# A change to a kernel

A Trainium2 kernel in raw Bass. Each change is traced through the code before it is run; then its result is given, and at the end why.

## The inputs

From the reference program:

~~~python
D_MODEL = 1024
BATCH = 1
SEQ = 512
DEPTH = 2
GDN_HEADS = 4
GDN_DK = 128
GDN_DV = 128
GDN_CONV = 4
GDN_CHUNK = 64
RWKV_HEADS = 8
RWKV_N = 64
RWKV_DECAY_LORA = 64
RWKV_AAA_LORA = 64
RWKV_GATE_LORA = 128
RWKV_LN_EPS = 64e-5
NSA_HEADS = 16
NSA_GROUPS = 2
NSA_HD = 64
CMP_LEN = 32
CMP_STRIDE = 16
CMP_HIDDEN = 256
SEL_BLOCK = 64
SEL_TOPN = 16
WINDOW = 512
NSA_QBLOCK = 64
ROPE_THETA = 500000.0
ROPE_DIM = NSA_HD // 4
D_FF = 4 * D_MODEL
NORM_EPS = 1e-6
GDN_QK_W = GDN_HEADS * GDN_DK
GDN_V_W = GDN_HEADS * GDN_DV
GDN_CONV_W = 2 * GDN_QK_W + GDN_V_W
GDN_W = GDN_CONV_W + GDN_V_W + 2 * GDN_HEADS
RWKV_W = RWKV_HEADS * RWKV_N
RWKV_IN_W = 3 * RWKV_W + RWKV_DECAY_LORA + RWKV_AAA_LORA + RWKV_GATE_LORA
AB_IN_W = GDN_W + RWKV_IN_W
AB_OUT_W = GDN_V_W + RWKV_W
NSA_KV_W = NSA_GROUPS * NSA_HD
NSA_IN_W = NSA_HEADS * NSA_HD + 6 * NSA_KV_W + 3 * NSA_HEADS
NSA_OUT_W = NSA_HEADS * NSA_HD
N_EVEN = (DEPTH + 1) // 2
N_ODD = DEPTH // 2
~~~

The reference program's inputs, by name, type and shape:

~~~text
x: float32 [1, 512, 1024]
positions: int32 [1, 512]
norm_mix_pre: float32 [2, 1024]
norm_mix_post: float32 [2, 1024]
norm_ffn_pre: float32 [2, 1024]
norm_ffn_post: float32 [2, 1024]
w_ffn_up: float32 [2, 1024, 4096]
w_ffn_down: float32 [2, 4096, 1024]
ab_w_in: float32 [1, 1024, 3848]
ab_w_out: float32 [1, 1024, 1024]
gdn_conv: float32 [1, 4, 1536]
gdn_a_log: float32 [1, 4]
gdn_dt_bias: float32 [1, 4]
gdn_norm: float32 [1, 128]
rwkv_mu: float32 [1, 1792]
rwkv_w0: float32 [1, 512]
rwkv_w2: float32 [1, 64, 512]
rwkv_a0: float32 [1, 512]
rwkv_a2: float32 [1, 64, 512]
rwkv_g2: float32 [1, 128, 512]
rwkv_k_k: float32 [1, 512]
rwkv_k_a: float32 [1, 512]
rwkv_r_k: float32 [1, 8, 64]
rwkv_ln_w: float32 [1, 512]
rwkv_ln_b: float32 [1, 512]
nsa_w_in: float32 [1, 1024, 1840]
nsa_w_out: float32 [1, 1024, 1024]
nsa_pe_k: float32 [1, 32, 64]
nsa_w1_k: float32 [1, 2048, 256]
nsa_w2_k: float32 [1, 256, 64]
nsa_pe_v: float32 [1, 32, 64]
nsa_w1_v: float32 [1, 2048, 256]
nsa_w2_v: float32 [1, 256, 64]
~~~

## The kernel

This version passes the check below. Parts that the changes do not touch are left out, as marked.

~~~python
from contextlib import ExitStack
import numpy as np
import concourse.bass as bass
from concourse import mybir
F32 = mybir.dt.float32
F32R = mybir.dt.float32r
I32 = mybir.dt.int32
ALU = mybir.AluOpType
ACT = mybir.ActivationFunctionType
AX = mybir.AxisListType
P = 128
T = 512
NT = T // P
D = 1024
KD = D // P
FF = 4096
NF = FF // P
RING = 4
# ... lines 19 to 23 left out
QH, KG, HD = 16, 2, 64
HPG = QH // KG
NCMP = 32
HALF = 8
# ... lines 28 to 30 left out
C_OUT0 = 32
C_MLP0 = 40
C_IN1 = 104
C_CMP = 120
C_OUT1 = 128
C_MLP1 = 136
N_CHUNK = 200
def columns(parts):
    at, off = 0, {}
    for name, n in parts:
        off[name] = (at, at + n)
# ... lines 42 to 46 left out
C_OFF, C_N = columns(CONST_PARTS)
# ... lines 48 to 55 left out
        lo, hi = C_OFF[name]
# ... lines 57 to 63 left out
    half = (r < 64).astype(np.float32)
# ... lines 65 to 82 left out
        self.e, self.sem, self.base, self.n = eng, sem, 0, 0
    def link(self, ins):
        ins.then_inc(self.sem, 1)
        self.n += 1
        self.e.wait_ge(self.sem, self.base + self.n)
    def sig(self, ins, sem, value):
        ins.then_inc(sem, 1)
        self.e.wait_ge(sem, value)
# ... lines 91 to 98 left out
def program(nc, wstream, x, pos, params, consts, rows, out):
    with ExitStack() as ctx:
        sems = {}
        def sem(name):
            if name not in sems:
                sems[name] = ctx.enter_context(nc.semaphore(name))
            return sems[name]
        def sb(name, shape, dt=F32, c=ctx):
            return c.enter_context(nc.sbuf_tensor(name, shape, dt))
        bank = [ctx.enter_context(nc.psum_tensor(f"bank{i}", [P, 512], F32)) for i in range(8)]
        ring = sb("ring", [P, RING, D])
# ... lines 110 to 118 left out
        spare_act = sb("spare_act", [P, 1])
        st = sb("st", [P, 64])
        def C(name):
            return con[:, C_OFF[name][0]:C_OFF[name][1]]
        def PR(name):
            return par[:, P_OFF[name][0]:P_OFF[name][1]]
        ident, ones, incl, bones = C("ident"), C("ones"), C("incl"), C("bones")
        eps = C("eps")[:, 0:1]
# ... lines 127 to 129 left out
        def dense(c, tag):
            return [sb(f"{n}{tag}", [P, k, w], F32R, c=c) for n, k, w in
                    (("uh", KD, T), ("ul", KD, T), ("wh", RING, D), ("wl", RING, D))]
# ... lines 133 to 157 left out
        S = sb("S", [P, GH, P], c=l0t)
# ... lines 159 to 180 left out
        HF = NF // 2
# ... lines 182 to 194 left out
        DM = [uh_m, ul_m, wh_m, wl_m]
        DD = [uh_m, ul_m] + [x[:, :, :].rearrange("p (a b) t -> p a (b t)", a=RING) for x in (uh_m, ul_m)]
        ml.close()
# ... lines 198 to 203 stand in the diff
        def stored(c):
            b = SLOT[c] if c < NTB else None
# ... lines 206 to 208 left out
        def stream(sp):
            def load(c):
                sp.dma_start(slot(c), wstream[stored(c)]).then_inc(slot_sems[c], 16)
            for i in range(NT):
                sp.dma_start(xres[:, i, :], x_d[:, i, :]).then_inc(sem(f"x_in{i}"), 16)
            load(0)
            load(1)
            sp.dma_start(par[:, 0:P_EARLY], params[:, 0:P_EARLY]).then_inc(sem("par_early"), 16)
            load(2)
            sp.dma_start(par[:, P_EARLY:], params[:, P_EARLY:]).then_inc(sem("par_loaded"), 16)
            sp.dma_start(con[:, C_EARLY:], consts[:, C_EARLY:]).then_inc(sem("con_loaded"), 16)
            load(3)
            first = C_OUT0 // RING - 1
            def refill(it, c, base):
                sp.wait_ge(sem("w_lo"), it * RING + (base + c + 1))
                sp.dma_start(slot(c), wstream[bass.ds(it * RING + (base + RING + c), 1)].rearrange("a p d -> (a p) d")).then_inc(slot_sems[c], 16)
            for c in range(RING, C_OUT0):
# ... lines 226 to 234 stand in the diff
                a.e.wait_ge(sem("w_used"), it * per + c + 1)
            a.sig(a.e.activation(dn[2][:, c % RING, :], slot(c), ACT.Copy), sem("w_hi"), it * per + c + 1)
        def used(eng, c, it=0, per=0):
            eng.wait_ge(sem("w_used"), it * per + (c + 1 + RING))
        def split_lo(v, dn, c, it=0, per=0):
            v.e.wait_ge(sem("w_hi"), it * per + c + 1)
            v.sig(v.e.tensor_tensor(dn[3][:, c % RING, :], slot(c), dn[2][:, c % RING, :].bitcast(F32), ALU.subtract), sem("w_lo"), it * per + c + 1)
        def weights(pe, c, it=0, per=0):
            pe.wait_ge(sem("w_lo"), it * per + c + 1)
        def mm3(pe, out, lh, ll, rh, rl, start, stop):
            pe.matmul(out, lh, rh, start=start, stop=False)
            pe.matmul(out, lh, rl, start=False, stop=False)
            return pe.matmul(out, ll, rh, start=False, stop=stop)
# ... lines 248 to 257 left out
        def norm_act(a, dn, ut):
            def high(i):
                a.e.wait_ge(sem("turned"), i + 1)
                for h in range(2):
                    hi, _, src = turned(dn, i, h)
                    a.sig(a.e.activation(hi, src, ACT.Copy), sem("high_done"), 2 * i + h + 1)
# ... lines 264 to 272 left out
        def norm_dve(v, dn, ut, row):
            def low(i):
                for h in range(2):
                    hi, lo, src = turned(dn, i, h)
# ... lines 277 to 293 left out
        def half(h):
# ... lines 295 to 299 left out
        def turn_tile(pe, n, i):
            if n == 1 and i >= 2:
                pe.wait_ge(sem("u_low"), 4 * n + i - 1)
            for h in range(2):
                pe.wait_ge(sem("u_new"), 8 * n + 2 * i + h + 1)
                for q in range(4):
                    ins = pe.transpose(bank[TURN_BANK[n][i] + h][:, q * P:(q + 1) * P], ffo[:, i, (4 * h + q) * P:(4 * h + q + 1) * P], ident)
                ins.then_inc(sem("n_turned"), 1)
# ... lines 308 to 344 left out
                v.link(ins) if h == 0 else v.sig(ins, sem("u_low"), 4 * n + i + 1)
# ... lines 346 to 424 left out
                pe.wait_ge(sem("shifted"), 1)
# ... lines 426 to 495 left out
                ins.then_inc(sem("w_used"), 1)
# ... lines 497 to 509 left out
                    ins.then_inc(sem("w_used"), 1)
            return z_products
        def pass_over(pe, c):
            pe.wait_ge(slot_sems[c % RING], 16 * (c // RING + 1))
            pe.wait_ge(sem("w_lo"), c)
            for nm in ("w_hi", "w_lo"):
                pe.sem_inc(sem(nm), 1)
# ... lines 517 to 631 left out
                    e.wait_ge(sem("shifted"), j - 1)
# ... lines 633 to 640 left out
                e.wait_ge(sem("shifted"), MIXED.index(KK0 + b) + 1)
# ... lines 642 to 679 left out
                    e.wait_ge(sem("shifted"), 1)
# ... lines 681 to 684 left out
                    e.wait_ge(sem("shifted"), 2)
# ... lines 686 to 716 left out
        def b4(i):
            return bank[i][:, :].rearrange("p (h c) -> p h c", h=4)
# ... lines 719 to 761 left out
                    e.wait_ge(sem("aux_loaded"), 16)
# ... lines 763 to 848 left out
            def turn_k(n):
                pe.wait_ge(sem("cum_read"), 2 * n + 1)
                turn(5, lambda q: fT[:, KB + q, tcol(n)])
# ... lines 852 to 1027 left out
            pe.sem_inc(sem("w_used"), 1)
# ... lines 1029 to 1165 left out
            e.dma_start(rowbuf[:, :], rows[4:5, :].to_broadcast([P, D])).then_inc(sem("aux_loaded"), 16)
# ... lines 1167 to 1207 left out
            e.dma_start(xres[:, :, :], x_d).then_inc(sem("aux_loaded"), 16)
# ... lines 1209 to 1418 left out
            a.sig(a.e.activation(o_weights(k)[0], slot(c), ACT.Copy), sem("w_hi"), c + 1)
        def weight_lo(v, first, k):
            c = first + k
            v.e.wait_ge(sem("w_hi"), c + 1)
            hi, lo = o_weights(k)
            v.sig(v.e.tensor_tensor(lo, slot(c), hi.bitcast(F32), ALU.subtract), sem("w_lo"), c + 1)
        def oproj_pe(pe, first, n, turn_o=None):
# ... lines 1426 to 1455 left out
                product(3, 1, k).then_inc(sem("w_used"), 1)
# ... lines 1457 to 1495 left out
                e.wait_ge(sem("aux_loaded"), 32)
# ... lines 1497 to 1531 left out
        J = HF // 2
# ... lines 1533 to 1548 left out
                    pe.wait_ge(sem("u_low"), 8 * c + 3)
# ... lines 1550 to 1554 left out
                    pe.wait_ge(sem("u_low"), 8 * c + 4)
                    for s in range(4):
                        up(s, 0, 3 * P, T).then_inc(sem("w_used"), 1)
# ... lines 1558 to 1563 left out
                    up(s, it, 0, T).then_inc(sem("w_used"), 1)
# ... lines 1565 to 1573 left out
                    ins.then_inc(sem("w_used"), 1)
# ... lines 1575 to 1583 left out
                        ins.then_inc(sem("w_used"), 1)
# ... lines 1585 to 1595 left out
                    ins.then_inc(sem("w_used"), 1)
# ... lines 1597 to 1644 left out
        def mlp_dve(v, first, c):
# ... lines 1646 to 1676 left out
            def scale(i):
                r = ffo[:, i, half(1)]
                d_ready(e, first, c, i)
                v.sig(e.tensor_tensor(r, bank[i][:, :], r, ALU.add), sem("right_sum"), 4 * c + i + 1)
# ... lines 1681 to 1706 left out
        l1 = ExitStack()
        KVW = 2 * HD
        QW = QH * HD
        l1p = ExitStack()
        D1 = [sb(n, [P, KD, T], F32R, c=l1p) for n in ("uh1", "ul1")] + DM[2:]
        l1p.close()
        qT = sb("qT", [P, QH, T], F32R, c=l1)
        f1 = sb("f1", [P, NT, QW + 6 * KVW + 3 * QH], c=l1)
        posi = sb("posi", [P, NT + 1], I32, c=l1)
# ... lines 1716 to 1750 stand in the diff
        rsc = sb("rsc", [P, 2, NT], c=l1c)
        om = sb("om", [P, 2, NT, HD], c=l1c)
        l1c.close()
        l1.close()
# ... lines 1755 to 1802 stand in the diff
                v.link(e.tensor_tensor(ang[:, :, m, :], posf[:, :].unsqueeze(2).to_broadcast([P, NT + 1, HALF]),
                                       C("ifreq").unsqueeze(1).to_broadcast([P, NT + 1, HALF]), ALU.mult))
                v.link(e.tensor_scalar(rnd[:, :, m, :], ang[:, :, m, :], float(1 / (2 * np.pi)), 0.25 * m, ALU.mult, ALU.add))
            v.link(e.tensor_scalar(rnd[:, :, :, :], rnd[:, :, :, :], ROUND, None, ALU.add))
            v.link(e.tensor_scalar(rnd[:, :, :, :], rnd[:, :, :, :], ROUND, None, ALU.subtract))
            for part in TWO_PI:
# ... lines 1809 to 1970 stand in the diff
        def cmp_pe(pe, g):
            if 1 <= g < 9:
# ... lines 1973 to 2000 left out
        def cmp_act(a, g):
            e = a.e
            if g in (11, 13):
                k = (g - 11) // 2
                e.wait_ge(sem("cs_sub"), k + 1)
                e.activation(sc_c[:, 2 * k:2 * k + 2], sc_c[:, 2 * k:2 * k + 2], ACT.Exp).then_inc(sem("cs_exp"), 1)
            if g - 1 in PC_AT:
                i = PC_AT[g - 1]
                e.wait_ge(sem("pc_turned"), i + 1)
                e.activation(pcT[:, i, :, :], b4(CB), ACT.Copy).then_inc(sem("pcT_done"), 1)
        def cmp_dve(v, g):
# ... lines 2012 to 2014 left out
            two = lambda k: slice(2 * k, 2 * k + 2)
# ... lines 2016 to 2061 left out
        def att_pool(g):
            e = g.e
            e.memset(yat[:, :, :], 0.0)
            e.memset(vx[:, :, :, :, HD:], 1.0)
            for b, v0 in enumerate((VS, VW)):
                ins = e.tensor_copy(vx[:, :, b, :, 0:HD], f1[:, :, v0:v0 + KVW].rearrange("p k (g d) -> p k g d", d=HD))
            ins.then_inc(sem("v_in"), 1)
# ... lines 2069 to 2124 left out
        def att_act(a):
            e = a.e
            def exps(g, i):
                w = (i + 1) * P
                e.wait_ge(sem("s_max"), NT * g + max(i, 1) + 1)
                e.activation(pb[:, i, 0:w], s_of(i), ACT.Exp, bias=nmax[:, g % 2, i:i + 1]).then_inc(sem("p_sb"), 1)
            for i in range(NT):
                exps(0, i)
            for g in range(NG):
                cmp_act(a, g)
                turned_out(e, g, 1)
                turned_out(e, g, 2)
                for i in range(NT):
                    if i == 2:
                        turned_out(e, g, 3)
                    if g + 1 < NG:
                        exps(g + 1, i)
        def att_dve(v):
# ... lines 2143 to 2146 left out
            def combine(g):
# ... lines 2148 to 2154 left out
                e.tensor_tensor(om[:, b], o[:, :, 0:HD], w.unsqueeze(2).to_broadcast([P, NT, HD]), ALU.mult).then_inc(sem("combined"), 1)
# ... lines 2156 to 2172 left out
        def yturn_pe(pe):
            for i in range(NT):
                for k in range(KD):
                    ins = pe.transpose(bank[2 * i + k // 4][:, (k % 4) * P:(k % 4 + 1) * P], yat[:, i, k * P:(k + 1) * P], ident)
                ins.then_inc(sem("turned"), 1)
        def yturn_act(a):
            for i in range(NT):
                a.e.wait_ge(sem("turned"), 12 + i + 1)
                for h in range(2):
                    hi, _, src = turned(DM, i, h)
                    a.sig(a.e.activation(hi, src, ACT.Copy), sem("high_done"), 16 + 2 * i + h + 1)
        def yturn_dve(v):
            for i in range(NT):
                for h in range(2):
                    v.e.wait_ge(sem("high_done"), 16 + 2 * i + h + 1)
                    hi, lo, src = turned(DM, i, h)
                    v.link(v.e.tensor_tensor(lo, src, hi.bitcast(F32), ALU.subtract))
        block = ctx.enter_context(nc.Block())
        @block.sync
        def _(sp):
            stream(sp)
        @block.gpsimd
        def _(pool):
            g = Chain(pool, sem("pool_chain"))
            g.link(pool.memset(spare[:, :], 0.0))
            g.link(pool.memset(fT[:, :, 0:PAD], 0.0))
# ... lines 2199 to 2210 stand in the diff
            pe.wait_ge(sem("con_early"), 16)
            norm_pe0(pe)
            meet(pe, 1)
            z_products = proj0_pe(pe)
            turn_o = chunk_pe(pe, z_products)
            oproj_pe(pe, C_OUT0, 0, turn_o)
# ... lines 2217 to 2228 stand in the diff
        def _(act):
            a = Chain(act, sem("act_chain"))
# ... lines 2231 to 2237 left out
            row_in(act, 1)
            pre_in(act, 2, prerow)
# ... lines 2240 to 2251 stand in the diff
            for i in range(NT):
                act.wait_ge(sem("x_new"), 24 + 2 * i + 2)
# ... lines 2254 to 2256 left out
        def _(dve):
# ... lines 2258 to 2261 left out
            chunk_dve(v)
            oproj_dve(v, 0, C_OUT0)
# ... lines 2264 to 2275 stand in the diff
    k, n = w.shape[0] // P, w.shape[1] // cols
    a = w.reshape(k // kper, kper, P, n, cols).transpose(3, 0, 2, 1, 4)
    return a.reshape(n * (k // kper), P, kper * cols)
def kernel(**inputs):
# ... lines 2280 to 2292 left out
    gates = nq[:, 1792:1840].reshape(D, KG, HPG, 3).transpose(0, 3, 2, 1).reshape(D, 48)
# ... lines 2294 to 2299 left out
    half = FF // 2
# ... lines 2301 to 2324 left out
    pos = _np.concatenate([p.reshape(NT, P).T, _np.concatenate([pc, pc, pc, pc])[:, None]], 1)
# ... lines 2326 to 2335 left out
~~~

## The check

Each version is built for the chip and then run in the instruction-level simulator with its race detector on. The run must end, and the outputs must be finite and agree with the reference within bounds. A version can fail by a data race, a semaphore race, a deadlock, NaN or inf, wrong values, a read of memory that it has not written, or a refusal by the build. The simulator fills memory that was never written with NaN and refuses most reads of bytes that still belong to an earlier tile. The race detector takes semaphore waits and drains, with what follows from them, as order. Queue order serves between TensorE's matmuls and transposes, except in the row-tile case below; on another engine it does not order a compute instruction's write after an earlier compute instruction's read, whatever the distance. It also counts as data races, when nothing orders them, two engines on one PSUM bank and 32-partition quadrant, reads included; two matmuls from different row tiles of one tiling mode into one bank and quadrant; and two Pool instructions in which different Q7 cores both read or both write the same 16 partitions, the cores being counted from each operand's start partition. A wait on an engine's compute instruction covers its earlier compute instructions. Most reads of SBUF or PSUM bytes last written under another tensor's name are refused, padding included.

## Change 1, to the kernel above

~~~diff
--- before.py
+++ after.py
@@ -198,6 +198,8 @@
         def meet(eng, n):
             eng.drain().then_inc(sem("stage_done"), 1)
             eng.wait_ge(sem("stage_done"), 4 * n)
+        GROUPS1 = (2, 3, 0, 1)
+        ORDER1 = [("in", d) for d in range(8)] + [x for j in range(8) for x in (("in", 8 + j), ("cmp", j))]
         slot_sems = [sem(f"w_loaded{s}") for s in range(RING)]
         def slot(c):
             return ring[:, c % RING, :]
@@ -226,9 +228,23 @@
                 sp.wait_ge(sem("w_lo"), c - RING + 1)
                 sp.dma_start(slot(c), wstream[stored(c)]).then_inc(slot_sems[c % RING], 16)
             sp.wait_ge(sem("yr_ready"), NT - 1)
-            with sp.Fori(0, N_CHUNK // RING - 1 - first) as it:
+            with sp.Fori(0, (C_IN1 - C_OUT0) // RING) as it:
                 for c in range(RING):
                     refill(it, c, first * RING)
+            for o in range(C_OUT1 - C_IN1):
+                c, last = C_IN1 + o, o - RING
+                if last < 0:
+                    sp.wait_ge(sem("w_lo"), C_IN1 + last + 1)
+                elif ORDER1[last][0] == "in":
+                    sp.wait_ge(sem("w_lo"), C_IN1 + ORDER1[last][1] + 1)
+                else:
+                    sp.wait_ge(sem("w_used"), RING + C_IN1 + last + 1)
+                kind, j = ORDER1[o]
+                at = C_IN1 + 4 * GROUPS1[j // 4] + j % 4 if kind == "in" else C_CMP + j
+                sp.dma_start(slot(c), wstream[at]).then_inc(slot_sems[c % RING], 16)
+            with sp.Fori(0, (N_CHUNK - C_OUT1) // RING) as it:
+                for c in range(RING):
+                    refill(it, c, C_OUT1 - RING)
         def split_hi(a, dn, c, it=0, per=0, reused=True):
             a.e.wait_ge(slot_sems[c % RING], it * (16 * per // RING) + 16 * (c // RING + 1))
             if reused:
@@ -1716,35 +1732,32 @@
         posf = sb("posf", [P, NT + 1], c=l1)
         ang = sb("ang", [P, NT + 1, 2, HALF], c=l1)
         rnd = sb("rnd", [P, NT + 1, 2, HALF], c=l1)
+        msk = sb("msk", [P, 2, P], F32R, c=l1)
+        kcT = sb("kcT", [P, 2, 2 * NCMP], F32R, c=l1)
+        gat = sb("gat", [P, QH, 2, NT], c=l1)
+        csn = sb("csn", [P, NT + 1, 2, HALF], c=l1)
+        sb("gap3", [P, 64], c=l1)
+        pb = sb("pb", [P, NT, T], c=l1)
+        sc_c = sb("sc_c", [P, NT, QH, NCMP], c=l1)
+        yat = sb("yat", [P, NT, QW], c=l1)
         kH = sb("kH", [P, 2, KG, T], F32R, c=l1)
         kL = sb("kL", [P, 2, KG, T], F32R, c=l1)
-        msk = sb("msk", [P, 2, P], F32R, c=l1)
-        l1y = ExitStack()
-        dupq = sb("dupq", [P, 2, QH, 2, HD], c=l1y)
-        l1y.close()
-        yat = sb("yat", [P, NT, QW], c=l1)
-        kcT = sb("kcT", [P, 2, 2 * NCMP], F32R, c=l1)
         vcb = sb("vcb", [P, KG, 4, HD], c=l1)
-        gat = sb("gat", [P, QH, 2, NT], c=l1)
-        csn = sb("csn", [P, NT + 1, 2, HALF], c=l1)
         l1a = ExitStack()
-        rot = sb("rot", [P, 4, NT, QH * HALF], c=l1a)
-        dup = sb("dup", [P, 2, KG, NT, 2, HD], c=l1a)
+        rot = sb("rot", [P, 4, NT, QH // 2 * HALF], c=l1a)
         X2 = sb("X2", [P, 2, KG, T + 32], c=l1a)
         XP = sb("XP", [P, 2, 16, KG, NCMP], c=l1a)
-        hc = sb("hc", [2 * NCMP, 2, 256], c=l1a)
         hcT = sb("hcT", [P, 4, 2 * NCMP], c=l1a)
         hrep = sb("hrep", [P, 2, KG, 4, NCMP], c=l1a)
         kcs = sb("kcs", [2 * NCMP, HD], c=l1a)
         kcp = sb("kcp", [2 * NCMP, 2, HD], c=l1a)
         vcr = sb("vcr", [P, KG, HD], c=l1a)
+        dq = sb("dq", [P, NT, QH // 2, 2, HD], c=l1a)
         l1a.close()
-        sc_c = sb("sc_c", [P, NT, QH, NCMP], c=l1)
         pc = sb("pc", [P, NT, KG, HPG, NCMP], c=l1)
         pcT = sb("pcT", [P, NT, 4, P], c=l1)
         cst = sb("cst", [P, 4, NT, QH], c=l1)
         l1c = ExitStack()
-        pb = sb("pb", [P, NT, T], c=l1c)
         pT = sb("pT", [P, 2, P * NT * (NT + 1) // 2], c=l1c)
         vx = sb("vx", [P, NT, 2, KG, HD + 1], c=l1c)
         nmax = sb("nmax", [P, 2, NT], c=l1c)
@@ -1755,48 +1768,256 @@
         KC, VC, KS, VS, KW, VW = (QW + i * KVW for i in range(6))
         GT = QW + 6 * KVW
         GROUP_W = [512, 512, 512, GT + 3 * QH - 1536]
+        def chunk1(d):
+            return C_IN1 + (d if d < 8 else 2 * d - 8)
+        def split1_hi(a, d):
+            c = chunk1(d)
+            a.e.wait_ge(slot_sems[c % RING], 16 * (c // RING + 1))
+            used(a.e, chunk1(d - 4))
+            a.sig(a.e.activation(D1[2][:, d % 4, :], slot(c), ACT.Copy), sem("w_hi"), C_IN1 + d + 1)
+        def split1_lo(v, d):
+            v.e.wait_ge(sem("w_hi"), C_IN1 + d + 1)
+            v.sig(v.e.tensor_tensor(D1[3][:, d % 4, :], slot(chunk1(d)), D1[2][:, d % 4, :].bitcast(F32), ALU.subtract), sem("w_lo"), C_IN1 + d + 1)
+        def columns_of(pos):
+            gr = GROUPS1[pos]
+            return gr * 512, GROUP_W[gr]
+        def dup_c(m):
+            return dq[:, m // 2, 4 * (m % 2):4 * (m % 2) + 4]
+        def dup_k(n):
+            return dq[:, 2 + n // 2, 4 * (n % 2):4 * (n % 2) + 4]
+        def dup_q(e, hf, i):
+            src = f1[:, i, hf * 512:hf * 512 + 512].rearrange("p (h d) -> p h d", d=HD).unsqueeze(2).to_broadcast([P, QH // 2, 2, HD])
+            return e.tensor_copy(dq[:, i], src) if hf == 0 else e.activation(dq[:, i], src, ACT.Copy)
+        K_BANK = (5, 6, 7, 5)
+        Q_BANK = lambda t: 2 + t % 6
         def proj1_pe(pe):
             uh, ul, wh, wl = D1
-            for gr in range(4):
-                if gr >= 2:
-                    pe.wait_ge(sem("f1_even"), 2 * (gr - 1))
-                    pe.wait_ge(sem("f1_odd"), 2 * (gr - 1))
-                for tiles in ((0, 1, 2), (3,)) if gr == 0 else (range(NT),):
-                    if gr == 0:
-                        pe.wait_ge(sem("u_low"), 4 + tiles[-1] + 1)
-                    for c in range(4):
-                        ch = C_IN1 + 4 * gr + c
-                        weights(pe, ch)
-                        for kk in range(2):
-                            k, w = 2 * c + kk, GROUP_W[gr]
-                            ws = slice(kk * 512, kk * 512 + w)
-                            for i in tiles:
-                                t = slice(i * P, (i + 1) * P)
-                                ins = mm3(pe, bank[(gr % 2) * 4 + i][:, 0:w], uh[:, k, t], ul[:, k, t], wh[:, ch % RING, ws], wl[:, ch % RING, ws], k == 0, k == KD - 1)
-                        if gr == 0 and c == 2 and 0 in tiles:
-                            turn_tile(pe, 1, 3)
-                        if tiles[-1] == NT - 1:
-                            ins.then_inc(sem("w_used"), 1)
-        def proj1_out(ch, odd):
-            split = split_hi if odd else split_lo
-            for gr in range(4):
-                for c in range(4 * gr, 4 * gr + 4):
-                    if 4 <= c + 2 < 16:
-                        split(ch, D1, C_IN1 + c + 2)
-                used(ch.e, C_IN1 + 4 * gr + 3)
-                for m, i in enumerate((1, 3) if odd else (0, 2)):
-                    w = GROUP_W[gr]
-                    dst, src = f1[:, i, gr * 512:gr * 512 + w], bank[(gr % 2) * 4 + i][:, 0:w]
-                    ins = ch.e.activation(dst, src, ACT.Copy) if odd else ch.e.tensor_copy(dst, src)
-                    ch.sig(ins, sem("f1_odd" if odd else "f1_even"), 2 * gr + m + 1)
-        def proj1_act(a):
-            a.e.dma_start(posi[:, :], pos).then_inc(sem("aux_loaded"), 16)
-            proj1_out(a, True)
+            def dense(d, tiles):
+                pos, c = d // 4, d % 4
+                w = columns_of(pos)[1]
+                pe.wait_ge(sem("w_lo"), C_IN1 + d + 1)
+                for kk in range(2):
+                    k, ws = 2 * c + kk, slice(kk * 512, kk * 512 + w)
+                    for i in tiles:
+                        if k == 0 and pos == 2:
+                            pe.wait_ge(sem("x2_done"), i + 1)
+                        if k == 0 and pos == 3:
+                            if i == 0:
+                                pe.wait_ge(sem("hc_done"), 1)
+                            else:
+                                pe.wait_ge(sem("q_lo"), (0, 4, 2, 3)[i])
+                        t = slice(i * P, (i + 1) * P)
+                        ins = mm3(pe, bank[(pos % 2) * 4 + i][:, 0:w], uh[:, k, t], ul[:, k, t], wh[:, c, ws], wl[:, c, ws], k == 0, k == KD - 1)
+                if NT - 1 in tiles:
+                    ins.then_inc(sem("w_used"), 1)
+            def in_f1(pos):
+                pe.wait_ge(sem("f1_even"), 2 * pos + 2)
+                pe.wait_ge(sem("f1_odd"), 2 * pos + 2)
+            def twice(b, q, src):
+                return pe.transpose(bank[b][:, q * P:(q + 1) * P], src.rearrange("p a d -> p (a d)"), ident)
+            def turn_c(m):
+                for i in range(NT):
+                    ins = twice(m, i, dup_c(m)[:, i])
+                ins.then_inc(sem("c_turned"), 1)
+            def turn_k(n):
+                pe.wait_ge(sem("dup_done"), n + 1)
+                if n == 3:
+                    pe.wait_ge(sem("q_lo"), 1)
+                for i in range(NT):
+                    ins = twice(K_BANK[n], i, dup_k(n)[:, i])
+                ins.then_inc(sem("q_turned"), 1)
+            def turn_q(t):
+                if t // 4 % 2 == 0:
+                    pe.wait_ge(sem("dupq_done"), 4 * (t // 8) + t % 4 + 1)
+                if t == 2:
+                    in_f1(3)
+                if t >= 6:
+                    pe.wait_ge(sem("q_lo"), 4 + t - 5)
+                for q in range(4):
+                    ins = twice(Q_BANK(t), q, dq[:, t % 4, 4 * (t // 4 % 2) + q])
+                ins.then_inc(sem("q_turned"), 1)
+            def compress(j):
+                c, kv = C_IN1 + 9 + 2 * j, j // 4
+                if j % 4 == 0:
+                    pe.wait_ge(sem("xp_done"), kv + 1)
+                pe.wait_ge(slot_sems[c % RING], 16 * (c // RING + 1))
+                for q in range(4):
+                    lp = 4 * (j % 4) + q
+                    for m in range(2):
+                        w = q * 256 + m * P
+                        ins = pe.matmul(bank[0 if kv else 4][:, m * 64:(m + 1) * 64], ring[:, c % RING, w:w + P], XP[:, kv, lp].rearrange("p g n -> p (g n)"),
+                                        start=(lp == 0 and m == 0), stop=(lp == 15 and m == 1))
+                ins.then_inc(sem("w_used"), 1)
+            for tiles in ((0, 1, 2), (3,)):
+                pe.wait_ge(sem("u_low"), 4 + tiles[-1] + 1)
+                for d in range(4):
+                    dense(d, tiles)
+                    if d == 2 and 0 in tiles:
+                        turn_tile(pe, 1, 3)
+            for d in range(4, 8):
+                dense(d, range(NT))
+                if d == 4:
+                    in_f1(0)
+                    turn_c(0)
+                    turn_c(1)
+                elif d == 5:
+                    turn_c(2)
+                    turn_c(3)
+            for d in range(8, 12):
+                dense(d, range(NT))
+                if d == 8:
+                    in_f1(1)
+                compress(d - 8)
+                if d == 9:
+                    turn_k(0)
+                    turn_k(1)
+                    turn_k(2)
+                if d == 10:
+                    turn_k(3)
+            for d in range(12, 16):
+                dense(d, (1, 2, 3, 0) if d == 12 else range(NT))
+                if d == 12:
+                    in_f1(2)
+                compress(d - 8)
+                if d == 13:
+                    for m in range(2):
+                        ins = pe.matmul(bank[1][0:64, 0:64], hcT[:, m, :], PR("w2k")[:, m * 64:(m + 1) * 64], start=(m == 0), stop=(m == 1))
+                    ins.then_inc(sem("cmp_turned"), 1)
+                if d == 14:
+                    pe.wait_ge(sem("cmp_copied"), 1)
+                    pe.transpose(bank[1][:, 0:64], kcp[:, :, :].rearrange("p a d -> p (a d)"), ident[0:64, 0:64]).then_inc(sem("cmp_turned"), 1)
+            pe.wait_ge(sem("w_lo"), C_IN1 + 16)
+            pe.sem_inc(sem("w_hi"), C_OUT1 - C_CMP)
+            pe.sem_inc(sem("w_lo"), C_OUT1 - C_CMP)
+            for t in range(16):
+                turn_q(t)
+                if t == 10:
+                    pe.wait_ge(sem("cmp_copied"), 3)
+                    for gr in range(KG):
+                        for m in range(2):
+                            ins = pe.matmul(bank[1][:, gr * 64:(gr + 1) * 64], hrep[:, m, gr].rearrange("p j n -> p (j n)"), PR("w2v")[:, m * 64:(m + 1) * 64],
+                                            start=(m == 0), stop=(m == 1))
+                    ins.then_inc(sem("cmp_turned"), 1)
         TWO_PI = (6.28125, 0.0019350051879882812, 3.019916050561733e-07)
         ROUND = 12582912.0
+        def f1_out(ch, pos, odd):
+            used(ch.e, chunk1(4 * pos + 3))
+            at, w = columns_of(pos)
+            for m, i in enumerate((1, 3) if odd else (0, 2)):
+                lo = 4 * HD if pos == 0 else 0
+                dst, src = f1[:, i, at + lo:at + w], bank[(pos % 2) * 4 + i][:, lo:w]
+                if pos == 0:
+                    two = bank[i][:, 0:lo].rearrange("p (a b d) -> p a b d", a=2, b=2).unsqueeze(3).to_broadcast([P, 2, 2, 2, HD])
+                    both = dq[:, 0:2, i::4]
+                    ch.e.activation(both, two, ACT.Copy) if odd else ch.e.tensor_copy(both, two)
+                ins = ch.e.activation(dst, src, ACT.Copy) if odd else ch.e.tensor_copy(dst, src)
+                ch.sig(ins, sem("f1_odd" if odd else "f1_even"), 2 * pos + m + 1)
+        def k_task(n):
+            return kH[:, n // 2, n % 2, :], kL[:, n // 2, n % 2, :], bank[K_BANK[n]][:, :]
+        def q_task(t):
+            q = qT[:, 4 * (t // 4):4 * (t // 4) + 4, (t % 4) * P:(t % 4 + 1) * P]
+            return q, b4(Q_BANK(t))
+        def rotary(v, x1, x2, sn, cs, t):
+            e = v.e
+            v.link(e.tensor_tensor(t[0], x1, cs, ALU.mult))
+            v.link(e.tensor_tensor(t[1], x2, sn, ALU.mult))
+            v.link(e.tensor_tensor(t[2], x2, cs, ALU.mult))
+            v.link(e.tensor_tensor(t[3], x1, sn, ALU.mult))
+            v.link(e.tensor_tensor(x1, t[0], t[1], ALU.subtract))
+            return e.tensor_tensor(x2, t[2], t[3], ALU.add)
+        def proj1_act(a):
+            e = a.e
+            e.dma_start(posi[:, :], pos).then_inc(sem("aux_loaded"), 16)
+            def shifted(m):
+                e.wait_ge(sem("c_turned"), m + 1)
+                kv, gr = m // 2, m % 2
+                a.link(e.activation(X2[0:64, kv, gr, 0:T], bank[m][0:64, :], ACT.Copy))
+                a.sig(e.activation(X2[64:128, kv, gr, 0:T - 1], bank[m][64:128, 1:T], ACT.Copy), sem("x2_done"), m + 1)
+            def key(n):
+                e.wait_ge(sem("q_turned"), n + 1)
+                hi, _, src = k_task(n)
+                a.sig(e.activation(hi, src, ACT.Copy), sem("q_hi"), n + 1)
+            def hidden(kv):
+                used(e, C_IN1 + 9 + 2 * (4 * kv + 3))
+                src = bank[0 if kv else 4][:, 0:P].rearrange("p (m c) -> p m c", m=2)
+                a.sig(e.activation(hcT[:, 2 * kv:2 * kv + 2, :], src, ACT.Silu), sem("hc_done"), kv + 1)
+            def query(t):
+                e.wait_ge(sem("q_turned"), 4 + t + 1)
+                hi, src = q_task(t)
+                a.sig(e.activation(hi, src, ACT.Copy, scale=HD ** -0.5), sem("q_hi"), 5 + t + 1)
+            split1_hi(a, 4)
+            split1_hi(a, 5)
+            e.wait_ge(sem("angles"), 1)
+            a.sig(e.activation(csn[:, :, :, :], ang[:, :, :, :], ACT.Sin), sem("angles"), 2)
+            f1_out(a, 0, True)
+            split1_hi(a, 6)
+            split1_hi(a, 7)
+            e.wait_ge(sem("zeroed"), 1)
+            shifted(0)
+            shifted(1)
+            split1_hi(a, 8)
+            shifted(2)
+            shifted(3)
+            split1_hi(a, 9)
+            f1_out(a, 1, True)
+            split1_hi(a, 10)
+            split1_hi(a, 11)
+            e.wait_ge(sem("f1_even"), 4)
+            a.sig(e.activation(f1[:, :, GT:GT + 3 * QH], f1[:, :, GT:GT + 3 * QH], ACT.Sigmoid), sem("gates"), 1)
+            key(0)
+            key(1)
+            key(2)
+            split1_hi(a, 12)
+            key(3)
+            e.activation(spare_act[:, :], eps, ACT.Silu)
+            split1_hi(a, 13)
+            hidden(0)
+            f1_out(a, 2, True)
+            split1_hi(a, 14)
+            split1_hi(a, 15)
+            e.activation(msk[:, 0, :], ident, ACT.Copy)
+            e.activation(msk[:, 1, :], C("neg"), ACT.Copy)
+            e.wait_ge(sem("cmp_turned"), 2)
+            a.sig(e.activation(kcT[:, 0, :], bank[1][:, 0:64], ACT.Copy), sem("q_hi"), 5)
+            f1_out(a, 3, True)
+            for t in range(16):
+                query(t)
+                if t == 1:
+                    hidden(1)
+                if 4 <= t < 8:
+                    if t == 4:
+                        e.wait_ge(sem("rotated"), 4)
+                    a.sig(dup_q(e, 1, t - 4), sem("dupq_done"), t + 1)
         def proj1_dve(v):
-            proj1_out(v, False)
             e = v.e
+            def turned_by(pos):
+                e.wait_ge(sem("f1_odd"), 2 * pos + 2)
+            def rotated(off, nh, n):
+                x = f1[:, :, off:off + nh * HD].rearrange("p i (h d) -> p i h d", d=HD)
+                sn, cs = (csn[:, 0:NT, m, :].unsqueeze(2).to_broadcast([P, NT, nh, HALF]) for m in range(2))
+                t = [rot[:, m, :, 0:nh * HALF].rearrange("p i (h d) -> p i h d", d=HALF) for m in range(4)]
+                v.sig(rotary(v, x[:, :, :, 0:HALF], x[:, :, :, HALF:2 * HALF], sn, cs, t), sem("rotated"), n)
+            def doubled(off, b):
+                for gr in range(KG):
+                    src = f1[:, :, off + gr * HD:off + (gr + 1) * HD].unsqueeze(2).to_broadcast([P, NT, 2, HD])
+                    v.sig(e.tensor_copy(dup_k(2 * b + gr), src), sem("dup_done"), 2 * b + gr + 1)
+            def windows(kv):
+                pe_c = PR("pe_k" if kv == 0 else "pe_v")
+                for gr in range(KG):
+                    e.wait_ge(sem("x2_done"), 2 * kv + gr + 1)
+                    for half in range(2):
+                        src = X2[:, kv, gr, 16 * half:16 * half + 512].rearrange("p (n b two) -> p b n two", b=8, two=2)[:, :, :, 0]
+                        pw = pe_c[:, 8 * half:8 * half + 8].unsqueeze(2).to_broadcast([P, 8, NCMP])
+                        ins = e.tensor_tensor(XP[:, kv, 8 * half:8 * half + 8, gr, :], src, pw, ALU.add)
+                        v.link(ins) if gr == 0 or half == 0 else v.sig(ins, sem("xp_done"), kv + 1)
+            def key(n):
+                e.wait_ge(sem("q_hi"), n + 1)
+                hi, lo, src = k_task(n)
+                v.sig(e.tensor_tensor(lo, src, hi.bitcast(F32), ALU.subtract), sem("q_lo"), n + 1)
+            def query(t):
+                e.wait_ge(sem("q_hi"), 5 + t + 1)
+                hi, src = q_task(t)
+                v.sig(e.scalar_tensor_tensor(hi[64:128], src[64:128], HD ** -0.5, hi[64:128].bitcast(F32), ALU.mult, ALU.subtract), sem("q_lo"), 4 + t + 1)
             e.wait_ge(sem("aux_loaded"), 48)
             v.link(e.tensor_copy(posf[:, :], posi[:, :]))
             for m in range(2):
@@ -1809,162 +2030,71 @@
                 v.link(e.scalar_tensor_tensor(ang[:, :, :, :], rnd[:, :, :, :], -part, ang[:, :, :, :], ALU.mult, ALU.add))
             v.link(e.tensor_scalar(ang[:, :, 1, :], ang[:, :, 1, :], float(np.pi / 2), None, ALU.add))
             v.sig(e.tensor_scalar(ang[:, :, :, :], ang[:, :, :, :], 3.1415925, -3.1415925, ALU.min, ALU.max), sem("angles"), 1)
-        def rotary(v, x1, x2, sn, cs, t):
-            e = v.e
-            v.link(e.tensor_tensor(t[0], x1, cs, ALU.mult))
-            v.link(e.tensor_tensor(t[1], x2, sn, ALU.mult))
-            v.link(e.tensor_tensor(t[2], x2, cs, ALU.mult))
-            v.link(e.tensor_tensor(t[3], x1, sn, ALU.mult))
-            v.link(e.tensor_tensor(x1, t[0], t[1], ALU.subtract))
-            v.link(e.tensor_tensor(x2, t[2], t[3], ALU.add))
-        def prep_pool(g):
-            for kv in range(2):
-                for gr in range(KG):
-                    src = f1[:, :, KC + kv * KVW + gr * HD:KC + kv * KVW + (gr + 1) * HD].unsqueeze(2).to_broadcast([P, NT, 2, HD])
-                    g.sig(g.e.tensor_copy(dup[:, kv, gr], src), sem("dup_done"), 2 * kv + gr + 1)
-            g.sig(g.e.memset(X2[:, :, :, T - 1:], 0.0), sem("zeroed"), 1)
-        def prep_act(a):
-            e = a.e
-            a.sig(e.activation(csn[:, :, :, :], ang[:, :, :, :], ACT.Sin), sem("angles"), 2)
-            def double(i):
-                if i >= 2:
-                    e.wait_ge(sem("q_turned"), 4 + 4 * (i - 1))
-                src = f1[:, i, 0:QW].rearrange("p (h d) -> p h d", d=HD).unsqueeze(2).to_broadcast([P, QH, 2, HD])
-                e.activation(dupq[:, i % 2], src, ACT.Copy).then_inc(sem("dupq_done"), 1)
-            e.wait_ge(sem("rotated"), 1)
-            for i in range(2):
-                double(i)
-            e.wait_ge(sem("zeroed"), 1)
-            for m in range(4):
-                e.wait_ge(sem("c_turned"), m + 1)
-                kv, gr = m // 2, m % 2
-                a.link(e.activation(X2[0:64, kv, gr, 0:T], bank[m][0:64, :], ACT.Copy))
-                a.sig(e.activation(X2[64:128, kv, gr, 0:T - 1], bank[m][64:128, 1:T], ACT.Copy), sem("x2_done"), m + 1)
-            for n in range(20):
-                e.wait_ge(sem("q_turned"), n + 1)
-                hi, _, src, scale = split_task(n)
-                a.sig(e.activation(hi, src, ACT.Copy, scale=scale), sem("q_hi"), n + 1)
-                if n in (7, 11):
-                    double((n - 7) // 4 + 2)
-                if n == 15:
-                    for kv in range(2):
-                        used(e, C_CMP + 4 * kv + 3)
-                        a.sig(e.activation(hc[:, kv, :], bank[kv][0:64, 0:256], ACT.Silu), sem("hc_done"), kv + 1)
-            e.wait_ge(sem("cmp_turned"), 4)
-            a.sig(e.activation(kcT[:, 0, :], bank[1][:, 0:64], ACT.Copy), sem("q_hi"), 21)
-            a.sig(e.activation(f1[:, :, GT:GT + 3 * QH], f1[:, :, GT:GT + 3 * QH], ACT.Sigmoid), sem("gates"), 1)
-            e.activation(msk[:, 0, :], ident, ACT.Copy)
-            e.activation(msk[:, 1, :], C("neg"), ACT.Copy)
-        def split_task(n):
-            if n < 4:
-                return kH[:, n // 2, n % 2, :], kL[:, n // 2, n % 2, :], bank[4 + n][:, :], 1.0
-            i, h = (n - 4) // 4, (n - 4) % 4
-            q = qT[:, 4 * h:4 * h + 4, i * P:(i + 1) * P]
-            return q, q[64:128], b4(4 + n % 4), HD ** -0.5
-        def prep_dve(v):
-            e = v.e
+            split1_lo(v, 4)
+            split1_lo(v, 5)
+            f1_out(v, 0, False)
+            split1_lo(v, 6)
+            split1_lo(v, 7)
             e.wait_ge(sem("angles"), 2)
-            for off, nh in ((0, QH), (KS, 2), (KW, 2)):
-                x = f1[:, :, off:off + nh * HD].rearrange("p i (h d) -> p i h d", d=HD)
-                sn, cs = (csn[:, 0:NT, m, :].unsqueeze(2).to_broadcast([P, NT, nh, HALF]) for m in range(2))
-                t = [rot[:, m, :, 0:nh * HALF].rearrange("p i (h d) -> p i h d", d=HALF) for m in range(4)]
-                rotary(v, x[:, :, :, 0:HALF], x[:, :, :, HALF:2 * HALF], sn, cs, t)
-                e.sem_inc(sem("rotated"), 1)
-            e.wait_ge(sem("c_turned"), 4)
-            for b, off in enumerate((KS, KW)):
-                for gr in range(KG):
-                    src = f1[:, :, off + gr * HD:off + (gr + 1) * HD].unsqueeze(2).to_broadcast([P, NT, 2, HD])
-                    v.sig(e.tensor_copy(dup[:, b, gr], src), sem("dup_done"), 5 + 2 * b + gr)
-            for kv in range(2):
-                pe_c = PR("pe_k" if kv == 0 else "pe_v")
-                for gr in range(KG):
-                    e.wait_ge(sem("x2_done"), 2 * kv + gr + 1)
-                    for half in range(2):
-                        src = X2[:, kv, gr, 16 * half:16 * half + 512].rearrange("p (n b two) -> p b n two", b=8, two=2)[:, :, :, 0]
-                        pw = pe_c[:, 8 * half:8 * half + 8].unsqueeze(2).to_broadcast([P, 8, NCMP])
-                        v.link(e.tensor_tensor(XP[:, kv, 8 * half:8 * half + 8, gr, :], src, pw, ALU.add))
-                e.sem_inc(sem("xp_done"), 1)
-            for n in range(20):
-                hi, lo, src, scale = split_task(n)
-                e.wait_ge(sem("q_hi"), n + 1)
-                if n < 4:
-                    ins = e.tensor_tensor(lo, src, hi.bitcast(F32), ALU.subtract)
-                else:
-                    ins = e.scalar_tensor_tensor(lo, src[64:128], scale, lo.bitcast(F32), ALU.mult, ALU.subtract)
-                v.sig(ins, sem("q_lo"), n + 1)
-            e.wait_ge(sem("cmp_turned"), 1)
-            v.sig(e.tensor_copy(hcT[:, :, :], bank[2][:, 0:256].rearrange("p (a c) -> p a c", a=4)), sem("cmp_copied"), 1)
-            for m in range(2):
-                for gr in range(KG):
-                    src = hcT[:, 2 + m, gr * NCMP:(gr + 1) * NCMP].unsqueeze(1).to_broadcast([P, 4, NCMP])
-                    v.link(e.tensor_copy(hrep[:, m, gr], src))
-            e.sem_inc(sem("cmp_copied"), 1)
-            e.wait_ge(sem("cmp_turned"), 2)
-            v.link(e.tensor_copy(kcs[:, :], bank[3][0:64, 0:64]))
-            t = [rot[0:64, m, 0, 0:HALF] for m in range(4)]
-            rotary(v, kcs[:, 0:HALF], kcs[:, HALF:2 * HALF], csn[0:64, NT, 0, :], csn[0:64, NT, 1, :], t)
-            v.sig(e.tensor_copy(kcp[:, :, :], kcs[:, :].unsqueeze(1).to_broadcast([2 * NCMP, 2, HD])), sem("cmp_copied"), 3)
-            e.wait_ge(sem("cmp_turned"), 3)
-            v.link(e.tensor_copy(vcr[:, :, :], bank[0][:, 0:128].rearrange("p (g d) -> p g d", g=2)))
-            for j in range(4):
-                v.link(e.tensor_scalar(vcb[:, :, j, :], vcr[:, :, :], C("hsel")[:, j:j + 1], None, ALU.mult))
-            e.wait_ge(sem("q_hi"), 21)
-            v.link(e.tensor_tensor(kcT[:, 1, :], bank[1][:, 0:64], kcT[:, 0, :].bitcast(F32), ALU.subtract))
+            turned_by(0)
+            rotated(KS, 2, 1)
+            doubled(KS, 0)
+            split1_lo(v, 8)
+            windows(0)
+            split1_lo(v, 9)
+            f1_out(v, 1, False)
+            turned_by(1)
+            rotated(KW, 2, 2)
+            doubled(KW, 1)
+            split1_lo(v, 10)
+            windows(1)
+            split1_lo(v, 11)
+            key(0)
+            key(1)
+            key(2)
+            split1_lo(v, 12)
+            key(3)
+            split1_lo(v, 13)
+            f1_out(v, 2, False)
+            split1_lo(v, 14)
+            split1_lo(v, 15)
+            turned_by(2)
+            rotated(0, QH // 2, 3)
             e.wait_ge(sem("gates"), 1)
             for b in range(2):
                 src = f1[:, :, GT + QH * (1 + b):GT + QH * (2 + b)].rearrange("p i h -> p h i")
                 v.link(e.tensor_copy(gat[:, :, b, :], src))
-        def prep_pe(pe):
-            def queries(i):
-                for h in range(4):
-                    n = 4 + 4 * i + h
-                    pe.wait_ge(sem("dupq_done"), i + 1)
-                    pe.wait_ge(sem("q_lo"), n - 3)
-                    for j in range(4):
-                        ins = pe.transpose(bank[4 + n % 4][:, j * P:(j + 1) * P], dupq[:, i % 2, 4 * h + j].rearrange("p a d -> p (a d)"), ident)
-                    ins.then_inc(sem("q_turned"), 1)
-            for m in range(4):
-                pe.wait_ge(sem("dup_done"), m + 1)
-                for i in range(NT):
-                    ins = pe.transpose(bank[m][:, i * P:(i + 1) * P], dup[:, m // 2, m % 2, i].rearrange("p a d -> p (a d)"), ident)
-                ins.then_inc(sem("c_turned"), 1)
-            for m in range(4):
-                pe.wait_ge(sem("dup_done"), 5 + m)
-                for i in range(NT):
-                    ins = pe.transpose(bank[4 + m][:, i * P:(i + 1) * P], dup[:, m // 2, m % 2, i].rearrange("p a d -> p (a d)"), ident)
-                ins.then_inc(sem("q_turned"), 1)
-            pe.wait_ge(sem("x2_done"), 4)
-            for kv in range(2):
-                queries(kv)
-                pe.wait_ge(sem("xp_done"), kv + 1)
-                for c in range(4):
-                    ch = C_CMP + 4 * kv + c
-                    pe.wait_ge(slot_sems[ch % RING], 16 * (ch // RING + 1))
-                    for q in range(4):
-                        lp = 4 * c + q
-                        ins = pe.matmul(bank[kv][0:64, 0:256], XP[:, kv, lp].rearrange("p g n -> p (g n)"), ring[:, ch % RING, q * 256:(q + 1) * 256],
-                                        start=(lp == 0), stop=(lp == 15))
-                    ins.then_inc(sem("w_used"), 1)
-                    used(pe, ch)
-                    pass_over(pe, ch)
-            queries(2)
-            queries(3)
-            pe.wait_ge(sem("hc_done"), 2)
-            for m in range(4):
-                ins = pe.transpose(bank[2][:, m * 64:(m + 1) * 64], hc[:, m // 2, (m % 2) * P:(m % 2 + 1) * P], ident[0:64, 0:64])
-            ins.then_inc(sem("cmp_turned"), 1)
-            pe.wait_ge(sem("cmp_copied"), 1)
-            for m in range(2):
-                ins = pe.matmul(bank[3][0:64, 0:64], hcT[:, m, :], PR("w2k")[:, m * 64:(m + 1) * 64], start=(m == 0), stop=(m == 1))
-            ins.then_inc(sem("cmp_turned"), 1)
-            pe.wait_ge(sem("cmp_copied"), 2)
-            for gr in range(KG):
-                for m in range(2):
-                    ins = pe.matmul(bank[0][:, gr * 64:(gr + 1) * 64], hrep[:, m, gr].rearrange("p j n -> p (j n)"), PR("w2v")[:, m * 64:(m + 1) * 64],
-                                    start=(m == 0), stop=(m == 1))
-            ins.then_inc(sem("cmp_turned"), 1)
-            pe.wait_ge(sem("cmp_copied"), 3)
-            pe.transpose(bank[1][:, 0:64], kcp[:, :, :].rearrange("p a d -> p (a d)"), ident[0:64, 0:64]).then_inc(sem("cmp_turned"), 1)
+            e.wait_ge(sem("cmp_turned"), 1)
+            v.link(e.tensor_copy(kcs[:, :], bank[1][0:64, 0:64]))
+            t = [rot[0:64, m, 0, 0:HALF] for m in range(4)]
+            v.link(rotary(v, kcs[:, 0:HALF], kcs[:, HALF:2 * HALF], csn[0:64, NT, 0, :], csn[0:64, NT, 1, :], t))
+            v.sig(e.tensor_copy(kcp[:, :, :], kcs[:, :].unsqueeze(1).to_broadcast([2 * NCMP, 2, HD])), sem("cmp_copied"), 1)
+            e.wait_ge(sem("q_hi"), 5)
+            v.sig(e.tensor_tensor(kcT[:, 1, :], bank[1][:, 0:64], kcT[:, 0, :].bitcast(F32), ALU.subtract), sem("cmp_copied"), 2)
+            f1_out(v, 3, False)
+            turned_by(3)
+            rotated(QW // 2, QH // 2, 4)
+            for n in range(16):
+                query(n)
+                if n == 5:
+                    e.wait_ge(sem("hc_done"), 2)
+                    for m in range(2):
+                        for gr in range(KG):
+                            src = hcT[:, 2 + m, gr * NCMP:(gr + 1) * NCMP].unsqueeze(1).to_broadcast([P, 4, NCMP])
+                            ins = e.tensor_copy(hrep[:, m, gr], src)
+                            v.link(ins) if m == 0 or gr == 0 else v.sig(ins, sem("cmp_copied"), 3)
+            e.wait_ge(sem("cmp_turned"), 3)
+            v.link(e.tensor_copy(vcr[:, :, :], bank[1][:, 0:128].rearrange("p (g d) -> p g d", g=2)))
+            for j in range(4):
+                v.link(e.tensor_scalar(vcb[:, :, j, :], vcr[:, :, :], C("hsel")[:, j:j + 1], None, ALU.mult))
+        def prep_pool(g):
+            g.e.wait_ge(sem("f1_even"), 2)
+            g.e.wait_ge(sem("f1_odd"), 2)
+            g.sig(g.e.memset(X2[:, :, :, T - 1:], 0.0), sem("zeroed"), 1)
+            g.e.wait_ge(sem("rotated"), 3)
+            g.e.wait_ge(sem("q_turned"), 4)
+            for i in range(NT):
+                g.sig(dup_q(g.e, 0, i), sem("dupq_done"), i + 1)
         CB = 3
         PC_AT = {16: 0, 17: 1, 19: 2, 20: 3}
         OC_AT = {18: 0, 21: 1, 22: 2, 23: 3, 24: 4, 25: 5, 26: 6, 27: 7}
@@ -2199,12 +2329,11 @@
             meet(pool, 1)
             proj0_pool(g)
             chunk_pool(g)
+            prep_pool(g)
             meet(pool, 2)
-            prep_pool(g)
+            att_pool(g)
             meet(pool, 3)
-            att_pool(g)
             meet(pool, 4)
-            meet(pool, 5)
         @block.tensor
         def _(pe):
             pe.sem_inc(sem("w_used"), RING)
@@ -2217,12 +2346,10 @@
             mlp_pe(pe, C_MLP0, 0)
             proj1_pe(pe)
             meet(pe, 2)
-            prep_pe(pe)
+            att_pe(pe)
             meet(pe, 3)
-            att_pe(pe)
+            yturn_pe(pe)
             meet(pe, 4)
-            yturn_pe(pe)
-            meet(pe, 5)
             oproj_pe(pe, C_OUT1, 2)
             mlp_pe(pe, C_MLP1, 1)
         @block.scalar
@@ -2240,12 +2367,10 @@
             mlp_act(a, C_MLP0, 0)
             proj1_act(a)
             meet(act, 2)
-            prep_act(a)
+            att_act(a)
             meet(act, 3)
-            att_act(a)
+            yturn_act(a)
             meet(act, 4)
-            yturn_act(a)
-            meet(act, 5)
             oproj_act(a, 2, C_OUT1)
             row_in(act, 3)
             mlp_act(a, C_MLP1, 1)
@@ -2264,12 +2389,10 @@
             mlp_dve(v, C_MLP0, 0)
             proj1_dve(v)
             meet(dve, 2)
-            prep_dve(v)
+            att_dve(v)
             meet(dve, 3)
-            att_dve(v)
+            yturn_dve(v)
             meet(dve, 4)
-            yturn_dve(v)
-            meet(dve, 5)
             oproj_dve(v, 2, C_OUT1)
             mlp_dve(v, C_MLP1, 1)
 def chunks_of(w, cols, kper):
~~~

### Trace

1. Hunks in order.
   - `GROUPS1` and `ORDER1` are added.
   - `stream`: the refill loop is cut at chunk 104. Positions 104..127 are unrolled in `ORDER1` order, and a loop for 128..199 follows.
   - Layout of `l1`: tensors are reordered; `gap3` and `dq` are new; `dup`, `dupq` and `hc` go; `rot` is halved.
   - `proj1_*` now holds the former `prep_*` work, using banks 0-7 and `w_hi`, `w_lo`, `w_used`, `q_hi`, `q_lo`, `q_turned`, `cmp_*`.
   - `prep_pool` moves before `meet(pool, 2)`. One meeting is removed on all four engines.

2. Stream counts. The first loop has (104-32)/4 = 18 trips from base 28, loading 32..103. `ORDER1` has 8+16 = 24 entries, matching 128-104. At o=0 the wait is `w_lo` >= 101; at o=4 it is 105. At o=13, last=9 is ("cmp",0), giving `w_used` >= 4+104+9+1 = 118, which is the count after `compress(0)` with the initial RING. `chunk1(8)`=112 and `chunk1(15)`=126 agree. The last loop has 18 trips and first waits for `w_lo` >= 125.

3. Layout. With small tensors padded to 32 bytes, qT 32768 + f1 29440 + posi/posf 64 + ang/rnd 640 + msk 1024 + kcT 512 + gat 512 + csn 320 + gap3 256 = 65536. The next pb, sc_c and yat total 32768 bytes, the size of `wh_m` plus `wl_m`. The gap therefore looks meant to place attention-only tensors over the live weight splits; the allocation of those splits is left out. qT covers `uh1`/`ul1`, but its first write, `query(0)`, waits for `q_turned` >= 5, a transpose queued after every dense product. The full space total cannot be formed.

4. Group position 0 (columns 1024..1535). Is `dq[:, 0:2, i::4]` what `dup_c` reads? Index (kv, 4*gr+i) is written; `dup_c(m)` reads dq[m//2, 4*(m%2)..+4]. They match. f1 columns KC and VC stay unwritten, and the printed later reads begin at KS. `in_f1(0)` stands before `turn_c(0)` overwrites bank 0.

5. Banks 0-3 at position 2 wait for `x2_done` i+1, after ScalarE's reads. `compress(0..3)` uses bank 4 after `in_f1(1)`. `turn_k` uses banks 5, 6, 7, 5; the second use of 5 waits for `q_lo` >= 1. At position 3, tiles 1, 2, 3 wait for `q_lo` 4, 2, 3, and tile 0 waits for `hc_done`. These match the last readers of banks 5, 6, 7 and 4. `compress(4..7)` uses bank 0 after `in_f1(2)`.

6. Compression accumulates two column blocks in one bank. Only lp=0, m=0 has `start`. The Trainium skill's PSUM page says that clears the bits of the whole bank over the written quadrants, so m=1 overwrites first and then adds. This is correct.

7. Queries. `turn_q(6)` reuses bank 2 after `q_lo` >= 5, query(0)'s last read. For t=2, bank 4 waits through `in_f1(3)`. The second fill of dq[:,0] by ScalarE follows `query(4)`, hence both `turn_q(0)` and `turn_q(4)`. Pool's first fill waits for `q_turned` >= 4 and `rotated` >= 3. In the low part, hi[64:128] holds the rounded value before it is replaced, as the removed `split_task` did.

8. Can the engines deadlock? `dense(8)` needs `x2_done`, fed by `turn_c` at d=4 and d=5. `dense(12)` needs `hidden(0)`, whose products end at d=11. At t=10 TensorE waits for `cmp_copied` 3, given after DVE's `query(5)`; `turn_q(5)` is already issued and `hidden(1)` runs at ScalarE's t=1. Slot loads for d=11 (o=14) need only `compress(0)` finished. No cycle appears.

9. The compression passing block was removed. It ran, per chunk, `used(pe, ch)` and then `pass_over(pe, ch)`. So TensorE waited for its own `w_used` increment, attached to the last matmul, before raising `w_lo`. The replacement is `pe.wait_ge(sem("w_lo"), C_IN1 + 16)` followed by `pe.sem_inc(sem("w_lo"), C_OUT1 - C_CMP)`. Is the last reader of the ring finished when `w_lo` goes from 120 to 128?

10. Slots: position 125 is `compress(6)` in slot 1 and 127 is `compress(7)` in slot 3. Their matmuls read `ring[:, c % RING, w:w + P]` directly. The refill of 129 waits for `w_lo` >= 126 and that of 131 for >= 128; both are met by the bare `sem_inc`. The value 120 comes from `split1_lo(15)`, which `dense(15)` had already awaited before `compress(7)` was issued. It therefore says nothing about `compress(7)`.

11. Does another wait cover it? The last unrolled load, o=23, waits for position 123 (`compress(5)`). The loop has no `w_used` wait. The `w_used` wait in `split1_hi(15)` is only for position 118. The next TensorE waits, in `turn_q`, come after the increment.

12. Could the increment itself stand for completion? The skill's PSUM page says a sequencer-only semaphore operation waits for earlier instructions to be dispatched, not completed, and that the increment belongs on the producing matmul. The unrolled part uses `w_used` for exactly these directly read chunks. The check's rule that a wait on an engine's compute instruction covers its earlier compute instructions leaves some doubt if it extends to a bare `sem_inc`. On the skill's statement, the DMA write of chunk 131 into slot 3 is unordered with the reads of `compress(7)`. Chunk 129 against `compress(6)` has the same gap.

13. Semaphore order: waits on `w_hi` and `w_lo` up to 120 precede the addition of 8, and the next increments come after the meetings. All engines now count meetings 2, 3, 4 alike, so `stage_done` is consistent.

14. Weighing: arithmetic, banks and progress hold in the printed lines. The gap is the ring refill after the last compression chunks, where the wait on completed use was lost. The forecast is a data race between the sync queue's DMA write and TensorE's ring reads, with doubt over how the detector treats a bare TensorE increment.

Verdict before the run: it fails with a data race (chance of passing: 37 in 100).

### Result

The version failed with a data race.

~~~text
RaceCondition: Single-core race (core 0)
WRITE(ring) without proper synchronization with prior op READ(ring) which is PE instruction #4613, but this WRITE is only synchronized with PE instructions through #4588. The current op is SDMA packets on HWDGE queue of SP (qSPDynamicHW) engines 0,1,2,3,4,5,6,7,8,9,10,11,12,13,14,15 (#136 on engine 0).
Prior Instruction I-5870 :  PE Matmult wait:S[w_loaded1]>=512 out=[dt.float32@bank0_set:[[512, 128], [1, 64]]] in=[dt.float32@XP_set+1536:[[2048, 128], [1, 64]], dt.float32@ring_set+1024:[[4096, 128], [1, 128]]] start_tensor_calc=False stop_tensor_calc=False tile_size=(128, 128) tile_position=(0, 0) 
Current Instruction I-241 :  SP DMACopy out=[dt.float32@ring_set+1024:[[4096, 128], [1, 1024]], R64[SP_bcreg0_lo:SP_bcreg0_hi]] in=[dt.float32@in_wstream_dram_set:R[SP_tmp_239][[1024, 128], [1, 1024]], R64[SP_bcreg0_lo:SP_bcreg0_hi]] queue=qSPDynamicHW mode=Copy oob_is_err=True cce_op=AluOpType.bypass single_packet=False ant_dge_precooked=True  update:S[w_loaded1]+=16
~~~

## Trying a fix

Steps 9 to 12 found this fault. The message shows step 10's second pair: PE #4613 waits for `w_loaded1` >= 512, chunk 125, with XP+1536 the first matmul of `compress(6)`; the write at ring+1024 is chunk 129. Step 10's chunk 131 needs the same missing `w_used` wait.

~~~diff
--- before.py
+++ after.py
@@ -1888,4 +1888,5 @@
                     pe.transpose(bank[1][:, 0:64], kcp[:, :, :].rearrange("p a d -> p (a d)"), ident[0:64, 0:64]).then_inc(sem("cmp_turned"), 1)
             pe.wait_ge(sem("w_lo"), C_IN1 + 16)
+            used(pe, C_OUT1 - 1)
             pe.sem_inc(sem("w_hi"), C_OUT1 - C_CMP)
             pe.sem_inc(sem("w_lo"), C_OUT1 - C_CMP)
~~~

`used(pe, C_OUT1 - 1)` waits for `w_used` >= 132, the initial 4 plus 128 chunks, reached by the last matmul of `compress(7)`. Only then does `w_lo` pass 120, so the loads of 129 and 131 follow every ring read. TensorE has already issued that matmul, so no cycle arises, and no space changes. A wrong left-out `w_used` count would block, but `hidden(1)` awaits the same value. A later hidden fault is the main doubt. Chance of passing: 85 in 100.

The patched version passed the check.

The pass confirms that the lost completion wait was the only fault this check finds; the patched version was not run on a chip. The patch cures it for chunk 129 and for chunk 131, though no run showed the pair of chunk 131 and `compress(7)` alone. The pair in the message, chunk 129 against `compress(6)`, is the first that step 10 names, not its second. It gives up an overlap: `turn_q(0)` can no longer be issued while `compress(7)` is in flight.

## Why change 1 failed

The deciding rule is in the Trainium skill's PSUM page: a sequencer-only increment fires once earlier instructions are dispatched, not completed. Before the change, `used(pe, ch)` stood in front of `pass_over(pe, ch)` in `prep_pe`, so each of these counts rose only after a matmul's own `w_used` increment. By that page a chip could also overwrite weights still being read; not run.

The trace in hindsight. The verdict before the run was right. Steps 9 to 11 decided it. The message names only the pair at position 125; the load of 131 against `compress(7)` was not run separately.

Step 8 is false in "need only `compress(0)` finished". At o=14, last=10 is ("in", 9), so that load itself waits for `w_lo` >= 114; `compress(0)` is the wait of the load queued before it. No cycle follows from this, and the patched version ran to its end.

The failure settles step 12's doubt: a bare TensorE `sem_inc` does not stand for completion of earlier matmuls. Step 3 rested partly on the left-out allocation of the weight splits.

To carry over. When an engine's bare `sem_inc` releases memory to be rewritten, check that the engine's last use of that memory is known to be complete. A wait before the `sem_inc` on an increment attached to that last instruction does this, and so does a drain, or a wait for that completion by the writer itself.
